# A change to a kernel

A Trainium2 kernel in raw Bass. Each change is traced through the code before it is run; then its result is given, and at the end why.

## The inputs

From the reference program:

~~~python
D_MODEL = 1024
BATCH = 1
SEQ = 512
DEPTH = 1
DEC_BATCH = 8
DEC_SEQ = 4
PAST_LEN = 2048
PAGE_SIZE = 128
HEAD_DIM = 64
NSA_HEADS = 8
NSA_KV_HEADS = 2
NSA_REP = NSA_HEADS // NSA_KV_HEADS
CMP_STRIDE = 16
CMP_BLOCK = 2 * CMP_STRIDE
CMP_HIDDEN = 2 * HEAD_DIM
SEL_BLOCK = 64
SEL_TOPN = 16
NSA_WINDOW = 512
NSA_QBLOCK = 64
DIL_HEADS = 4
DIL_CONFIGS = ((128, 1), (512, 4), (2048, 16))
N_DIL = 3
DIL_QBLOCK = 128
ROPE_THETA = 500000.0
ROPE_DIM = HEAD_DIM // 4
N_GROUPS = 4
EXPERTS_PER_GROUP = 8
N_EXPERTS = N_GROUPS * EXPERTS_PER_GROUP
EXPERT_TOPK = 2
EXPERT_FF = 256
MOE_BLOCK = 128
RMS_EPS = 1e-6
NSA_Q_DIM = NSA_HEADS * HEAD_DIM
NSA_KV_DIM = NSA_KV_HEADS * HEAD_DIM
DIL_DIM = DIL_HEADS * HEAD_DIM
SPLIT_POINTS = (NSA_Q_DIM,
                NSA_Q_DIM + 6 * NSA_KV_DIM,
                NSA_Q_DIM + 6 * NSA_KV_DIM + 3 * NSA_HEADS,
                NSA_Q_DIM + 6 * NSA_KV_DIM + 3 * NSA_HEADS + 3 * N_DIL * DIL_DIM)
~~~

The reference program's inputs, by name, type and shape:

~~~text
x_prompt: float32 [1, 512, 1024]
x_sample: float32 [8, 4, 1024]
cache_nsa_paged: float32 [1, 160, 128, 4, 2, 64]
cache_nsa_win: float32 [1, 8, 512, 2, 2, 64]
cache_dil_w128: float32 [1, 8, 128, 2, 4, 64]
cache_dil_w512: float32 [1, 8, 512, 2, 4, 64]
cache_dil_w2048: float32 [1, 8, 2048, 2, 4, 64]
page_table: int32 [8, 16]
norm_mix: float32 [1, 1024]
w_in: float32 [1, 1024, 5656]
cmp_pe_k: float32 [1, 32, 64]
cmp_w1_k: float32 [1, 2048, 128]
cmp_w2_k: float32 [1, 128, 64]
cmp_pe_v: float32 [1, 32, 64]
cmp_w1_v: float32 [1, 2048, 128]
cmp_w2_v: float32 [1, 128, 64]
w_branch_nsa: float32 [1, 512, 1024]
w_branch_dil: float32 [1, 256, 1024]
w_out: float32 [1, 1024, 1024]
norm_ffn: float32 [1, 1024]
router_grp_w: float32 [1, 1024, 4]
router_grp_b: float32 [1, 4]
router_exp_w: float32 [1, 1024, 32]
router_exp_b: float32 [1, 32]
expert_w_up: float32 [1, 32, 1024, 512]
expert_w_down: float32 [1, 32, 256, 1024]
norm_final: float32 [1024]
~~~

## The kernel

This version passes the check below. Parts that the changes do not touch are left out, as marked.

~~~python
import concourse.bass as bass
from concourse import mybir
from contextlib import ExitStack
import numpy as np
F32, I32, BF16 = mybir.dt.float32, mybir.dt.int32, mybir.dt.bfloat16
ALU, ACT, AX = mybir.AluOpType, mybir.ActivationFunctionType, mybir.AxisListType
P = 128
D = 1024
KD = D // P
TP, BS, SS = 512, 8, 4
TS = BS * SS
T = TP + TS
NT = TP // P
ROWS = [P] * NT + [TS]
HD, NH, KVH, REP = 64, 8, 2, 4
DH = 4
PAST, PAGE, NPAGE = 2048, 128, 16
STRIDE, CBLK = 16, 32
NCH = PAST // STRIDE
NCH_P = TP // STRIDE
QD, KVD, GD, DD = NH * HD, KVH * HD, 3 * NH, DH * HD
# ... lines 22 to 28 left out
HALF = 8
EPS = 1e-6
NEG = -1e30
FLOOR = -1e29
# ... lines 33 to 39 stand in the diff
MAXTURNS = -(-MAXBLK // PER_TURN)
MAXBLK = MAXTURNS * PER_TURN
MAXOVER = MAXBLK - NE
RING = 3
FIXED = NE // 2 - 2
SLOTS = MAXBLK * BLK
SCALE = HD ** -0.5
# ... lines 47 to 53 left out
    _c += _n
# ... lines 55 to 61 stand in the diff
def col_q(g):
# ... lines 63 to 65 left out
class Link:
    def __init__(self, eng, sem, base=None):
        self.eng, self.sem, self.base, self.n = eng, sem, base, 0
    def __call__(self, ins):
        self.n += 1
        ins.then_inc(self.sem, 1)
        if self.base is None:
            self.eng.wait_ge(self.sem, self.n)
        else:
            self.eng.wait_ge(self.sem, self.base + self.n + CREDIT)
# ... lines 76 to 86 left out
def bc(ap, axis, shape):
    return ap.unsqueeze(axis).to_broadcast(shape)
class Program:
    def __init__(self, nc, ins, consts, outs, ctx):
        self.nc, self.i, self.c, self.o, self.ctx = nc, ins, consts, outs, ctx
        self.uncredited = []
        self.used = []
    def sb(self, ctx, name, shape, dt=F32):
        return ctx.enter_context(self.nc.sbuf_tensor(name, shape, dt))
    def place_at(self, name, shape, dt=F32, skip=0):
        return self.nc.alloc_sbuf_tensor_at(name, shape, dt, offset=-(-self.nc.sbuf_base // 32) * 32 + skip)
    def parts_place(self, name, shape, skip=0):
        return self.place_at(name, shape, F32R, skip)
    def ps(self, ctx, name, shape):
        return ctx.enter_context(self.nc.psum_tensor(name, shape, F32))
    def sem(self, name):
        self.used.append(self.nc.alloc_semaphore(name=name))
        return self.used[-1]
# ... lines 105 to 109 left out
            def _(sp):
                sp.nop()
# ... lines 112 to 117 left out
            def _(sp):
                for s in self.uncredited:
                    sp.sem_inc(s, CREDIT)
        self.uncredited = []
    def norm_transpose(self, tag, xt, h, sq, gain, s_x, s_gain, hT, h_store=None, on_sync=None, on_pool=None,
                       s_ident=None, split=None):
# ... lines 124 to 163 left out
                def _(pool):
                    if on_pool is not None:
                        on_pool(pool)
# ... lines 167 to 272 left out
                def _(act):
                    with act.Fori(0, TURNS) as i:
                        for u in range(2):
                            copies(act, 0, act.copy, s_act, u, i)
                    copies(act, 0, act.copy, s_act, 0, TURNS)
                @block.gpsimd
                def _(pool):
                    self.bias_steps[0](pool)
# ... lines 281 to 331 left out
                    def put(dst, src):
                        self.n_rows_out += 1
                        sp.dma_start(dst, src).then_inc(self.s_rows_out, 16)
# ... lines 335 to 477 left out
        s_x = [self.sem(f"x_loaded{t}") for t in range(NT + 1)]
        s_id, s_gain, s_eps = self.sem("identity_loaded"), self.sem("gain_loaded"), self.sem("eps_and_zeros_ready")
# ... lines 480 to 485 left out
            def _(sp):
                for t in range(NT + 1):
                    sp.dma_start(rows[:ROWS[t], t, 0:D], self.x_src[t]).then_inc(s_x[t], 16)
            @block.scalar
            def _(act):
                act.dma_start(gain, self.i["norm_mix"][0].partition_broadcast(P)).then_inc(s_gain, 16)
                act.dma_start(self.ident[:, :], self.c["ident"]).then_inc(s_id, 16)
            @block.vector
            def _(dve):
                dve.memset(self.eps[:, :], EPS).then_inc(s_eps, 1)
                dve.memset(self.w2k[:, :, :], 0.0).then_inc(s_eps, 1)
# ... lines 497 to 555 left out
    def r(self, name):
        a, n = R_AT[name]
        return self.rs[:, a:a + n]
# ... lines 559 to 561 left out
    def compress_buffers(self, s, tag, n, tp, hp, kp, s_tp, s_ev, tp_per=8, ev_per=4):
# ... lines 563 to 565 left out
        b["s_h"] = [self.lsem(f"{tag}_hidden_summed{j}") for j in range(4)]
# ... lines 567 to 573 left out
        def transposes(kg):
            src_ready(kg)
            for half in range(2):
                pe.wait_ge(b["s_ev"][half], e0 + kg + CREDIT)
                for jj in range(4):
                    ins = pe.transpose(b["tp"][half][:, jj * n:(jj + 1) * n], src(kg, 4 * half + jj),
                                       self.ident[:n, :n])
                ins.then_inc(b["s_tp"], 1)
# ... lines 582 to 1077 left out
                def _(pe):
                    for c in range(C):
                        if c >= 2:
                            pe.wait_ge(s_ev, c - 1)
                        for t in range(NT):
                            ins = pe.transpose(tp[:, c % 2, t * P:(t + 1) * P], o_tok[:, t, c * P:(c + 1) * P], self.ident[:, :])
                        ins.then_inc(s_tp, 1)
                @block.vector
                def _(dve):
                    dve.wait_ge(self.s_pages, 8 * 16)
                    dve.tensor_scalar(ix[:, 1, :], ix[:, 0, :], float(PAGE // STRIDE), self.k("chunk_in_page"),
                                      ALU.mult, ALU.add).then_inc(s_ix, 1)
                    for c in range(C):
                        dve.wait_ge(s_tp, c + 1)
                        dve.tensor_copy(oT[:, c, 0:TP], tp[:, c % 2, :]).then_inc(s_ev, 1)
    def dilated_buffers(self):
        at = (self.nc.sbuf_top - 4 * 4 * SS * 2 * DD) // 32 * 32
# ... lines 1095 to 1124 left out
                def _(sp):
                    self.load_group1(sp, 0)
# ... lines 1127 to 1189 left out
                def _(pool):
                    pool.tensor_copy(self.vnew[:, 0:KVD], rows[:TS, t, C_VS:C_VS + KVD]).then_inc(s_vn, 1)
                    pool.tensor_copy(self.vnew[:, KVD:2 * KVD], rows[:TS, t, C_VW:C_VW + KVD]).then_inc(s_vn, 1)
                    for g in range(3):
                        c = col_q(g) + 2 * DD
                        pool.tensor_copy(self.vnew[:, 2 * KVD + g * DD:2 * KVD + (g + 1) * DD],
                                         rows[:TS, t, c:c + DD]).then_inc(s_vn, 1)
# ... lines 1197 to 1416 left out
    def sample_nsa(self, oT):
# ... lines 1418 to 1421 left out
        NB = PAST // 64
# ... lines 1423 to 1637 left out
                        link(dve.tensor_tensor(big[:, 1, :], big[:, 1, :], k("before"), ALU.mult))
# ... lines 1639 to 1672 left out
    def mix_places(self):
        at = -(-self.nc.sbuf_base // 32) * 32
        places = []
# ... lines 1676 to 1679 left out
    def load_w_up(self, sp, wu, slot, e):
        up = self.i["expert_w_up"][0]
        for u in range(2):
            sp.dma_start(wu[slot][:, u], up[bass.ds(e[u], 1)].rearrange("o (p k) f -> p (o k) f", p=P)).then_inc(self.s_wu[slot], 16)
    def load_w_down(self, sp, wd, slot, e):
# ... lines 1685 to 1700 stand in the diff
            s_r = [self.sem(f"mx_{name}_gated") for name in ("nsa", "dil")]
            s_v = self.sem("mx_mixed")
            s_wo = self.sem("mx_w_out_loaded")
            s_x = self.sem("mx_x_loaded")
# ... lines 1705 to 1715 stand in the diff
# ... lines 1716 to 1724 left out
                    sp.dma_start(wo[:, :, :], self.i["w_out"][0].rearrange("(k p) c -> p k c", p=P)).then_inc(s_wo, 16)
                    for t in range(NT + 1):
# ... lines 1727 to 1743 stand in the diff
                        if m % HK == 0:
                            pe.wait_ge(s_w[m // HK], 32)
                        for p, (c0, n) in enumerate(products):
                            if m >= 2:
                                pe.wait_ge(s_r[p], m - 1)
                            for half in range(2):
                                for k in range(n):
# ... lines 1751 to 1774 stand in the diff
                        if m > 0:
                            dve.wait_ge(s_v, m)
# ... lines 1777 to 1781 left out
# ... lines 1782 to 1800 stand in the diff
        gh = sb("g_onehot", [P, NTT, NG])
        ge = sb("group_logits", [P, NTT, NG, EPG])
        e8 = sb("e_logits", [P, NTT, EPG])
# ... lines 1804 to 1863 stand in the diff
                    act.activation(gx[:, :, :], gx[:, :, :], ACT.Exp).then_inc(s_e, 1)
                    act.wait_ge(s_sub, 2)
                    act.activation(sc[:, 5, :], sc[:, 5, :], ACT.Exp).then_inc(s_e, 1)
                @block.vector
                def _(dve):
                    link = Link(dve, s_d)
                    tt, ts, red = dve.tensor_tensor, dve.tensor_scalar, dve.tensor_reduce
                    def first_of_max(onehot, value, top, cand, order, n):
                        sh = [P, NTT, n]
                        link(red(top, value, AX.X, ALU.max))
                        link(tt(cand, value, bc(top, 2, sh), ALU.is_equal))
# ... lines 1875 to 1883 stand in the diff
                    link(tt(ge[:, :, :, :], lg[:, :, NG:L].rearrange("p t (g e) -> p t g e", g=NG),
# ... lines 1885 to 1887 left out
                    link(dve.scalar_tensor_tensor(e8[:, :, :], eh[:, 0], NEG, e8[:, :, :], ALU.mult, ALU.add))
# ... lines 1889 to 1900 stand in the diff
                    link(tt(sc[:, 4, :], sc[:, 4, :], sc[:, 3, :], ALU.mult))
                    link(dve.reciprocal(wt[:, 0, :], sc[:, 4, :]))
# ... lines 1903 to 1911 stand in the diff
                    link(red(st[:, :], sq[:, :, :], AX.X, ALU.add))
                    tt(en[:, :], st[:, :], nb[:, :], ALU.add)
                    link(dve.scalar_tensor_tensor(fs[:, :], st[:, :], float(BLK), r("over_slot"), ALU.mult, ALU.add))
                    link(tt(over[:, :, :], over[:, :, :], bc(fs[:, :], 1, [P, NTT, NE]), ALU.mult))
                    link(tt(posn[:, :, :], posn[:, :, :], over[:, :, :], ALU.add))
# ... lines 1917 to 1923 stand in the diff
                    link(tt(tf[:, :], r("block_no")[0:1, 0:MAXOVER:PER_TURN], en[0:1, NE - 1:NE].to_broadcast([1, MAXOVER // PER_TURN]), ALU.is_lt))
                    link(red(tn[:, :], tf[:, :], AX.X, ALU.add))
                    link(ts(tn[:, :], tn[:, :], 1.0, None, ALU.add))
# ... lines 1927 to 1949 stand in the diff
            tp = self.ps(s, "ex_tp", [P, 2, 512])
# ... lines 1951 to 1961 stand in the diff
# ... lines 1962 to 1968 left out
            s_y = [self.sem(f"ex_y_stored{q}") for q in range(2)]
# ... lines 1970 to 1976 left out
            with nc.Block() as block:
# ... lines 1978 to 2005 left out
                def _(pool):
# ... lines 2007 to 2012 left out
                    def scatter(pair, rows):
# ... lines 2014 to 2018 left out
                        pool.indirect_dma_start(self.y_d, bass.IndirectOffsetOnAxis(ap=rows, axis=0), ys[:, q, :], None,
                                                bounds_check=2 * T - 1, oob_is_err=False).then_inc(s_y[q], 16)
                    def gather_counted(pair):
# ... lines 2022 to 2024 left out
                        pool.tensor_copy(ix[:, q, :], table[:, bass.ds(p, 1), :].rearrange("p o x -> p (o x)")).then_inc(s_ix, 1)
# ... lines 2026 to 2028 left out
                    def scatter_counted(pair):
                        p, q, k, slot, use = pair
                        pool.wait_ge(s_y[q], 16 * k + 16)
                        pool.nop(nofuse=True)
                        pool.tensor_copy(iy[:, q, :], table[:, bass.ds(p, 1), :].rearrange("p o x -> p (o x)")).then_inc(s_iy, 1)
                        pool.wait_ge(s_iy, p - FIXED + 3 + CREDIT)
# ... lines 2035 to 2048 stand in the diff
                            gather(fixed(p + 4), table[:, p + 4, 0:1])
# ... lines 2050 to 2055 left out
                    for q in range(2):
                        pool.wait_ge(s_y[q], 16 * m + 16 * (FIXED // 2) + 16)
# ... lines 2058 to 2158 left out
                def _(dve):
                    def gate(pair):
                        p, q, k, slot, use = pair
                        dve.wait_ge(s_sl, p + 1 + CREDIT)
                        dve.tensor_tensor(ac[:, q, :], sl[:, q, :], up_ps[:, q, FF:2 * FF], ALU.mult).then_inc(s_ac, 1)
                    def copy_h(pair):
                        p, q, k, slot, use = pair
                        dve.wait_ge(s_t0, p + 1 + CREDIT)
                        dve.tensor_copy(hT[:, q, 0:4, :], half_h[0]).then_inc(s_hd, 1)
                    def copy_y(pair):
                        p, q, k, slot, use = pair
# ... lines 2170 to 2176 stand in the diff
                        if p + 1 < FIXED:
# ... lines 2178 to 2190 left out
    def finish(self, x2, wt):
# ... lines 2192 to 2194 left out
        with ExitStack() as s:
            yg = self.sb(s, "fi_y", [P, NT + 1, 2, D])
            gain = self.sb(s, "fi_gain", [P, D])
            sq = self.sb(s, "fi_sq", [P, D])
            ms = self.sb(s, "fi_ms", [P, 2, NT + 1])
# ... lines 2200 to 2207 left out
                    def norm(t):
                        n = ROWS[t]
                        dve.wait_ge(s_r, t + 1)
                        link(dve.reciprocal(ms[:n, 1, t:t + 1], ms[:n, 0, t:t + 1]))
                        dve.scalar_tensor_tensor(x2[:n, t, :], x2[:n, t, :], ms[:n, 1, t:t + 1], gain[:n, :],
                                                 ALU.mult, ALU.mult).then_inc(s_o, 1)
# ... lines 2214 to 2258 left out
    def put(name, parts):
        a, n = MASK_AT[name]
        masks[:, a:a + n] = np.concatenate(parts, 1)
# ... lines 2262 to 2271 left out
    def put(name, a):
        c, n = K_AT[name]
        out[:a.shape[0], c:c + n] = a.reshape(a.shape[0], n)
# ... lines 2275 to 2282 left out
    tok_d = seq * SS + step_d
    put("row_tok", tok[:, None] == np.arange(16)[None])
    put("row_tok_d", (tok_d[:, None] == np.arange(16)[None]) & used[:, None])
    tt = np.arange(TS)[:, None, None]
# ... lines 2287 to 2306 left out
def route_constants():
    out = np.zeros((P, R_WIDTH), np.float32)
    def put(name, a):
        c, n = R_AT[name]
        out[:, c:c + n] = a
    r = np.arange(P)[:, None]
    put("g_order", NG - np.arange(NG)[None])
# ... lines 2314 to 2320 stand in the diff
    put("e_no", np.arange(NE)[None])
# ... lines 2322 to 2325 left out
def decoder_layer(nc, ins, consts, outs):
    with ExitStack() as ctx:
        p = Program(nc, ins, consts, outs, ctx)
# ... lines 2329 to 2335 stand in the diff
        p.n_rows_out = 0
        p.ident = p.sb(ctx, "ident", [P, P])
        p.eps = p.sb(ctx, "eps", [P, 1])
# ... lines 2339 to 2346 stand in the diff
        sample_place = p.sb(sample, "sample_place", [P, max(2 * KD * WCH, K_WIDTH + 4 * P + 8 * TS + 4 * KVD + 3 * DD)])
        at = 0
# ... lines 2349 to 2373 left out
        QR = (NT + 1) * QD
        w_upper = p.parts_place("w_in_upper", [P, 2, KD, WCH])
        p.merge_w_upper = p.parts_place("merge_w_upper", [P, MERGE_RING, KD, P], skip=4 * QR)
        place = p.sb(rows_life, "qrot_and_o_tok", [P, QR + NT * (QD + DD)])
# ... lines 2378 to 2381 left out
        with ExitStack() as source:
            pc_src = p.sb(source, "prompt_cmp_source", [NCH_P, 4, STRIDE, HD])
            hT = p.sb(source, "hT_upper", [P, KD, T], F32R)
            with ExitStack() as s:
# ... lines 2386 to 2388 left out
                s_w, s_x, s_gain, beside, tables_loaded = p.first_loads(rows, gain, w)
                split = (hT_rest, lambda t: rows[:, t, 0:KD * ROWS[t]].rearrange("p (k r) -> p k r", k=KD))
                p.norm_transpose("mix", rows[:, :, 0:D], rows[:, :, D:2 * D], rows[:, 2, 2 * D:3 * D], gain,
                                 s_x, s_gain, hT, split=split, **beside)
# ... lines 2393 to 2405 left out
        sample.close()
# ... lines 2407 to 2438 stand in the diff
    ("nsa_rows_prompt", (1, 1, TP, 4, KVH, HD)), ("nsa_rows_sample", (1, BS, SS, 4, KVH, HD)),
# ... lines 2440 to 2452 left out
    arrays, ins, consts, outs = {}, {}, {}, {}
# ... lines 2454 to 2456 left out
        ins[name] = nc.dram_tensor(f"in_{name}", a.shape, mybir.dt.from_np(a.dtype), kind="ExternalInput").ap()
# ... lines 2458 to 2466 left out
~~~

## The check

Each version is built for the chip and then run in the instruction-level simulator with its race detector on. The run must end, and the outputs must be finite and agree with the reference within bounds. A version can fail by a data race, a semaphore race, a deadlock, NaN or inf, wrong values, a read of memory that it has not written, or a refusal by the build. The simulator fills memory that was never written with NaN and refuses most reads of bytes that still belong to an earlier tile.

## Change 1, to the kernel above

~~~diff
--- before.py
+++ after.py
@@ -33,7 +33,7 @@
 NG, EPG, NE, FF = 4, 8, 32, 256
 BLK = 64
 PER_TURN = 4
-NOBODY = 1 << 20
+NOBODY = 1 << 12
 MAXOVER = (2 * T - 1) // BLK
 MAXBLK = NE + MAXOVER
 MINTURNS = NE // PER_TURN
@@ -55,7 +55,8 @@
 K_WIDTH = _c
 R_AT, _c = {}, 0
 for _name, _n in (("g_order", NG), ("e_order", EPG), ("is_token", NT + 1), ("token_id", 4 * (NT + 1)), ("ones", P), ("earlier", P),
-                  ("e_before", NE * NE), ("block_no", MAXOVER), ("e_no", NE), ("e_slot", NE), ("over_slot", NE)):
+                  ("e_before", NE * NE), ("block_no", MAXOVER), ("e_no", NE), ("e_slot", NE), ("over_slot", NE),
+                  ("limits", 8), ("block_from", MAXBLK + 1), ("place", BLK)):
     R_AT[_name] = (_c, _n)
     _c += _n
 R_WIDTH = _c
@@ -1685,16 +1686,21 @@
         down = self.i["expert_w_down"][0]
         for u in range(2):
             sp.dma_start(wd[slot][:, u], down[bass.ds(e[u], 1)].rearrange("o (p c) f -> p (o c) f", p=P)).then_inc(self.s_wd[slot], 16)
-    def mix(self, oT, x2, gain, places, wu, wd):
+    def mix(self, oT, x2, gain, places, wu, wd, h2T, h2, sq, lg):
         nc = self.nc
         HT = T // 2
         HK = KD // 2
+        QT = D // 4
+        L = NG + NE
+        LAST = 2 * NT
         products = [(0, 4), (4, 2)]
         with ExitStack() as s:
             w, sg, pr = places
             mixT = self.sb(s, "mx_mixT", [P, KD, T])
             wo = self.sb(s, "mx_w_out", [P, KD, D])
+            ms = self.sb(s, "ffn_ms", [P, 2, NT + 1])
             ps = self.ps(s, "mx_ps", [P, 8, 512])
+            logits = ps[:, 3, 0:(NT + 1) * L].rearrange("p (t l) -> p t l", l=L)
             s_w = [self.sem(f"mx_branch_w_loaded{h}") for h in range(2)]
             s_g = [self.sem(f"mx_gates_loaded{h}") for h in range(2)]
             s_p = [self.sem(f"mx_{name}_summed") for name in ("nsa", "dil")]
@@ -1705,11 +1711,21 @@
             s_mt = self.sem("mx_residual_summed")
             s_xr = self.sem("mx_x2_ready")
             s_gain = self.sem("ffn_gain_loaded")
-            self.s_router = self.sem("router_inputs_loaded")
-            s_z = self.sem("no_token_ready")
-            self.s_zs = self.sem("slots_cleared")
+            s_router = self.sem("router_inputs_loaded")
+            s_sq, s_rms = self.sem("ffn_squares_summed"), self.sem("ffn_rms_ready")
+            s_h = self.sem("ffn_h_ready")
+            s_st = [self.sem(f"ffn_h_stored{j}") for j in range(3)]
+            s_tp = self.sem("ffn_transposed")
+            s_ev = [self.sem("ffn_hT_by_dve"), self.sem("ffn_hT_by_act")]
+            s_pad = self.sem("ffn_hT_padded")
+            s_l = self.sem("rt_logits_summed")
+            s_dve = self.sem("ffn_dve_chain")
+            self.s_hz = self.sem("ex_h_zeroed")
+            self.s_rb = self.sem("rt_ones_and_earlier_cast")
             self.s_wu = [self.sem(f"ex_w_up_loaded{pair}") for pair in range(RING)]
             self.s_wd = [self.sem(f"ex_w_down_loaded{pair}") for pair in range(RING)]
+            def turned(t, half):
+                return ps[:, 4 + 2 * (t % 2) + half, :].rearrange("p (a r) -> p a r", a=4)
             with nc.Block() as block:
                 @block.sync
                 def _(sp):
@@ -1727,17 +1743,25 @@
                         sp.dma_start(x2[:ROWS[t], t, :], self.x_src[t]).then_inc(s_x, 16)
                     sp.dma_start(gain[:, :], self.i["norm_ffn"][0].partition_broadcast(P)).then_inc(s_gain, 16)
                     wr, bias = self.wr, self.router_bias
-                    sp.dma_start(wr[:, :, 0:NG], self.i["router_grp_w"][0].rearrange("(k p) g -> p k g", p=P)).then_inc(self.s_router, 16)
-                    sp.dma_start(wr[:, :, NG:NG + NE], self.i["router_exp_w"][0].rearrange("(k p) g -> p k g", p=P)).then_inc(self.s_router, 16)
-                    sp.dma_start(bias[:, 0:NG], self.i["router_grp_b"][0].partition_broadcast(P)).then_inc(self.s_router, 16)
-                    sp.dma_start(bias[:, NG:NG + NE], self.i["router_exp_b"][0].partition_broadcast(P)).then_inc(self.s_router, 16)
-                    sp.dma_start(self.rs[:, :], self.c["route"]).then_inc(self.s_router, 16)
-                    sp.wait_ge(s_z, 1)
-                    sp.dma_start(self.tok_d.rearrange("(p c) o -> p (c o)", p=P), self.no_token[:, :]).then_inc(self.s_zs, 16)
+                    sp.dma_start(wr[:, :, 0:NG], self.i["router_grp_w"][0].rearrange("(k p) g -> p k g", p=P)).then_inc(s_router, 16)
+                    sp.dma_start(wr[:, :, NG:NG + NE], self.i["router_exp_w"][0].rearrange("(k p) g -> p k g", p=P)).then_inc(s_router, 16)
+                    sp.dma_start(bias[:, 0:NG], self.i["router_grp_b"][0].partition_broadcast(P)).then_inc(s_router, 16)
+                    sp.dma_start(bias[:, NG:NG + NE], self.i["router_exp_b"][0].partition_broadcast(P)).then_inc(s_router, 16)
+                    sp.dma_start(self.rs[:, :], self.c["route"]).then_inc(s_router, 16)
                     sp.wait_ge(s_v, KD)
-                    for pair in range(2):
-                        self.load_w_up(sp, wu, pair, (2 * pair, 2 * pair + 1))
-                        self.load_w_down(sp, wd, pair, (2 * pair, 2 * pair + 1))
+                    self.load_w_up(sp, wu, 0, (0, 1))
+                    self.load_w_down(sp, wd, 0, (0, 1))
+                    for t in range(NT + 1):
+                        sp.wait_ge(s_h, t + 1)
+                        sp.dma_start(self.h2_d[t * P:t * P + ROWS[t], :], h2[:ROWS[t], t % 3, :]).then_inc(s_st[t % 3], 16)
+                    for j in range(3):
+                        sp.wait_ge(s_st[j], 16 * (NT // 3 + (j <= NT % 3)))
+                    sp.wait_ge(s_mt, LAST + 1)
+                    self.load_w_up(sp, wu, 2, (4, 5))
+                    self.load_w_down(sp, wd, 2, (4, 5))
+                    sp.wait_ge(s_l, 1)
+                    self.load_w_up(sp, wu, 1, (2, 3))
+                    self.load_w_down(sp, wd, 1, (2, 3))
                 @block.tensor
                 def _(pe):
                     for m in range(KD):
@@ -1751,24 +1775,89 @@
                                     ins = pe.matmul(ps[:, 4 * (m % 2) + 2 * p + half, 0:HT], w[:, c0 + k, m * P:(m + 1) * P],
                                                     oT[:, c0 + k, half * HT:(half + 1) * HT], start=k == 0, stop=k == n - 1)
                             ins.then_inc(s_p[p], 1)
+                    def residual(n):
+                        t, half = divmod(n, 2)
+                        if n >= 3:
+                            pe.wait_ge(s_xr, n - 2)
+                        for k in range(KD):
+                            if n == 0:
+                                pe.wait_ge(s_v, k + 1)
+                            if n < LAST:
+                                ins = pe.matmul(ps[:, n % 3, :], mixT[:, k, t * P:(t + 1) * P],
+                                                wo[:, k, half * 512:(half + 1) * 512], start=k == 0, stop=k == KD - 1)
+                                continue
+                            for j in range(4):
+                                ins = pe.matmul(ps[32 * j:32 * j + 32, n % 3, 0:QT], mixT[:, k, TP:T],
+                                                wo[:, k, j * QT:(j + 1) * QT], start=k == 0, stop=k == KD - 1)
+                        ins.then_inc(s_mt, 1)
+                    def transposes(t):
+                        n = ROWS[t]
+                        pe.wait_ge(s_h, t + 1)
+                        if t >= 2:
+                            pe.wait_ge(s_ev[0], t - 1)
+                            pe.wait_ge(s_ev[1], t - 1)
+                        for k in range(KD):
+                            ins = pe.transpose(turned(t, k // 4)[:, k % 4, :n], h2[:n, t % 3, k * P:(k + 1) * P], self.ident[:n, :n])
+                            if k % 4 == 3:
+                                ins.then_inc(s_tp, 1)
+                    def router(t):
+                        pe.wait_ge(s_ev[0], t + 1)
+                        pe.wait_ge(s_ev[1], t + 1)
+                        for k in range(KD):
+                            ins = pe.matmul(logits[:, t, :], h2T[:, k, t * P:(t + 1) * P], self.wr[:, k, :], start=k == 0, stop=k == KD - 1)
+                        return ins
                     pe.wait_ge(s_wo, 16)
                     pe.wait_ge(s_r[0], KD)
                     pe.wait_ge(s_r[1], KD)
-                    for n in range(2 * (NT + 1)):
-                        t, half = divmod(n, 2)
-                        if n >= 8:
-                            pe.wait_ge(s_xr, n - 7)
-                        for k in range(KD):
-                            if n == 0:
-                                pe.wait_ge(s_v, k + 1)
-                            ins = pe.matmul(ps[:ROWS[t], n % 8, :], mixT[:, k, t * P:t * P + ROWS[t]],
-                                            wo[:, k, half * 512:(half + 1) * 512], start=k == 0, stop=k == KD - 1)
-                        ins.then_inc(s_mt, 1)
+                    for t in range(NT):
+                        residual(2 * t)
+                        if t > 0:
+                            transposes(t - 1)
+                        residual(2 * t + 1)
+                        if t == 1:
+                            pe.wait_ge(s_router, 80)
+                        if t > 0:
+                            router(t - 1)
+                    residual(LAST)
+                    transposes(NT - 1)
+                    router(NT - 1)
+                    transposes(NT)
+                    pe.wait_ge(s_pad, 1)
+                    router(NT).then_inc(s_l, 1)
                 @block.gpsimd
                 def _(pool):
-                    pool.memset(self.no_token[:, :], NOBODY).then_inc(s_z, 1)
+                    pool.wait_ge(s_v, KD)
+                    pool.memset(h2T[:, :, T:(NT + 1) * P], 0.0).then_inc(s_pad, 1)
+                    pool.memset(self.ex_h[:, :, :], 0.0).then_inc(self.s_hz, 1)
+                    pool.wait_ge(s_router, 80)
+                    pool.tensor_copy(self.ones_earlier[:, :], self.rs[:, R_AT["ones"][0]:R_AT["ones"][0] + 2 * P]).then_inc(self.s_rb, 1)
+                @block.scalar
+                def _(act):
+                    def rms(t):
+                        n = ROWS[t]
+                        act.wait_ge(s_xr, min(2 * t + 2, LAST + 1))
+                        if t == 0:
+                            act.wait_ge(s_v, KD)
+                        else:
+                            act.wait_ge(s_sq, t)
+                        act.activation(sq[:n, :], x2[:n, t, :], ACT.Square, accum_out=ms[:n, 0, t:t + 1]).then_inc(s_sq, 1)
+                        act.wait_ge(s_sq, t + 1)
+                        act.activation(ms[:n, 0, t:t + 1], ms[:n, 0, t:t + 1], ACT.Sqrt, bias=self.eps[:n, :],
+                                       scale=1.0 / D).then_inc(s_rms, 1)
+                    def copy_hT(t):
+                        n = ROWS[t]
+                        act.wait_ge(s_tp, 2 * t + 2)
+                        act.copy(h2T[:, 4:8, t * P:t * P + n], turned(t, 1)[:, :, :n]).then_inc(s_ev[1], 1)
+                    rms(0)
+                    for t in range(1, NT):
+                        copy_hT(t - 1)
+                        rms(t)
+                    rms(NT)
+                    copy_hT(NT - 1)
+                    copy_hT(NT)
                 @block.vector
                 def _(dve):
+                    link = Link(dve, s_dve)
                     for m in range(KD):
                         if m % HK == 0:
                             dve.wait_ge(s_g[m // HK], 32)
@@ -1782,19 +1871,51 @@
                         for p in range(2):
                             dve.wait_ge(s_r[p], m + 1)
                         dve.tensor_tensor(mixT[:, m, :], pr[:, 0, :], pr[:, 1, :], ALU.add).then_inc(s_v, 1)
-                    dve.wait_ge(s_x, 16 * (NT + 1))
-                    for n in range(2 * (NT + 1)):
+                    def add(n):
                         t, half = divmod(n, 2)
                         dve.wait_ge(s_mt, n + 1)
-                        part = x2[:ROWS[t], t, half * 512:(half + 1) * 512]
-                        dve.tensor_tensor(part, ps[:ROWS[t], n % 8, :], part, ALU.add).then_inc(s_xr, 1)
-            return s_gain
-    def route_tiles(self, s):
+                        if n < LAST:
+                            part = x2[:, t, half * 512:(half + 1) * 512]
+                            dve.tensor_tensor(part, ps[:, n % 3, :], part, ALU.add).then_inc(s_xr, 1)
+                            return
+                        for j in range(4):
+                            part = x2[:TS, t, j * QT:(j + 1) * QT]
+                            ins = dve.tensor_tensor(part, ps[32 * j:32 * j + 32, n % 3, 0:QT], part, ALU.add)
+                        ins.then_inc(s_xr, 1)
+                    def norm(t):
+                        n = ROWS[t]
+                        dve.wait_ge(s_rms, t + 1)
+                        link(dve.reciprocal(ms[:n, 1, t:t + 1], ms[:n, 0, t:t + 1]))
+                        if t >= 3:
+                            dve.wait_ge(s_st[t % 3], 16 * (t // 3))
+                        dve.scalar_tensor_tensor(h2[:n, t % 3, :], x2[:n, t, :], ms[:n, 1, t:t + 1], gain[:n, :],
+                                                 ALU.mult, ALU.mult).then_inc(s_h, 1)
+                    def copy_hT(t):
+                        n = ROWS[t]
+                        dve.wait_ge(s_tp, 2 * t + 1)
+                        dve.tensor_copy(h2T[:, 0:4, t * P:t * P + n], turned(t, 0)[:, :, :n]).then_inc(s_ev[0], 1)
+                    dve.wait_ge(s_x, 16 * (NT + 1))
+                    dve.wait_ge(s_gain, 16)
+                    for t in range(NT):
+                        add(2 * t)
+                        if t > 0:
+                            copy_hT(t - 1)
+                        add(2 * t + 1)
+                        if t == 0:
+                            dve.wait_ge(s_v, KD)
+                        norm(t)
+                    add(LAST)
+                    copy_hT(NT - 1)
+                    norm(NT)
+                    copy_hT(NT)
+                    dve.wait_ge(s_router, 80)
+                    dve.wait_ge(s_l, 1)
+                    dve.tensor_tensor(lg[:, :, :], logits, bc(self.router_bias[:, :], 1, [P, NT + 1, L]), ALU.add)
+    def route_tiles(self, s, lg):
         NTT = NT + 1
         L = NG + NE
         def sb(name, shape, dt=F32):
             return self.sb(s, "rt_" + name, shape, dt)
-        lg = sb("logits", [P, NTT, L])
         gx = sb("g_exp", [P, NTT, NG])
         sc = sb("scalars", [P, 8, NTT])
         gc = sb("g_cand", [P, NTT, NG])
@@ -1804,60 +1925,65 @@
         ec = sb("e_cand", [P, NTT, EPG])
         eh = sb("e_onehot", [P, 2, NTT, EPG])
         oh = sb("onehot", [P, 2, NTT, NE])
-        both = sb("both", [P, NTT, NE])
+        both = sb("both", [P, NTT, NE], BF16)
         cnt = sb("count", [P, NE])
         nb = sb("blocks", [P, NE])
-        sq = sb("before", [P, NE, NE])
+        before = sb("before", [P, NE * NE])
+        sq = before[:, :].rearrange("p (e f) -> p e f", e=NE)
+        wid = before[:, 0:4 * NTT * MAXBLK].rearrange("p (n x b) -> p n x b", n=2 * NTT, x=2)
+        lm = sb("limits_passed", [P, NE, 8])
+        reaches = sb("slot_reaches_block", [P, MAXOVER * NE])
+        ge2 = reaches[:, 0:2 * NTT * (MAXBLK + 1)].rearrange("p (n b) -> p n b", n=2 * NTT)
+        be = reaches[0:1, :].rearrange("p (n e) -> p n e", n=MAXOVER)
+        bo = sb("block_onehot", [P, 2 * NTT, MAXBLK])
+        bn = sb("block_of_slot", [P, 2 * NTT])
+        po = sb("place_onehot", [P, 2 * NTT, BLK])
         st = sb("start", [P, NE])
         fs = sb("over_from", [P, NE])
         en = sb("end", [P, NE])
         posn = sb("slot", [P, NTT, NE])
         over = sb("over", [P, NTT, NE])
         df = sb("dest_f", [P, 2, NTT])
-        be = sb("block_expert_f", [1, MAXOVER, NE])
         bf = sb("block_expert_s", [1, MAXOVER])
         tf = sb("turns_f", [1, MAXOVER // PER_TURN])
         tn = sb("turns_n", [1, 1])
-        return lg, gx, sc, gc, gh, ge, e8, ec, eh, oh, both, cnt, nb, sq, st, fs, en, posn, over, df, be, bf, tf, tn
-    def route(self, tiles, h2T, wt, dest, blk, turns, wu, wd):
+        return lg, gx, sc, gc, gh, ge, e8, ec, eh, oh, both, cnt, nb, sq, lm, ge2, bo, bn, po, wid, st, fs, en, posn, over, df, be, bf, tf, tn
+    def route(self, tiles, wt, blk, turns):
         nc = self.nc
         r = self.r
         NTT = NT + 1
         L = NG + NE
         with ExitStack() as s:
             wr, bias = self.wr, self.router_bias
-            lg, gx, sc, gc, gh, ge, e8, ec, eh, oh, both, cnt, nb, sq, st, fs, en, posn, over, df, be, bf, tf, tn = tiles
-            ids = self.token_ids
-            ps = self.ps(s, "rt_logits_ps", [P, NTT, L])
+            lg, gx, sc, gc, gh, ge, e8, ec, eh, oh, both, cnt, nb, sq, lm, ge2, bo, bn, po, wid, st, fs, en, posn, over, df, be, bf, tf, tn = tiles
             pp = self.ps(s, "rt_pos_ps", [P, NTT + 1, NE])
-            s_l = self.sem("rt_logits_summed")
+            tb = self.ps(s, "rt_table_ps", [P, 2, MAXBLK // 2])
             s_d = self.sem("rt_dve_chain")
             s_sub = self.sem("rt_differences_ready")
             s_e = self.sem("rt_exp_done")
             s_oh = self.sem("rt_onehots_ready")
             s_pp = self.sem("rt_positions_summed")
-            s_ds = self.sem("rt_slots_ready")
-            self.s_sc = self.sem("tokens_scattered")
+            s_id = self.sem("rt_ids_placed")
+            s_tb = self.sem("rt_table_summed")
+            self.s_tab = self.sem("token_table_ready")
+            ones, earlier = self.ones_earlier[:, 0:P], self.ones_earlier[:, P:2 * P]
             with nc.Block() as block:
-                @block.sync
-                def _(sp):
-                    sp.wait_ge(s_l, 1)
-                    self.load_w_up(sp, wu, 2, (4, 5))
-                    self.load_w_down(sp, wd, 2, (4, 5))
                 @block.tensor
                 def _(pe):
-                    pe.wait_ge(self.s_router, 80)
-                    for t in range(NTT):
-                        for k in range(KD):
-                            ins = pe.matmul(ps[:, t, :], h2T[:, k, t * P:(t + 1) * P], wr[:, k, :], start=k == 0, stop=k == KD - 1)
-                    ins.then_inc(s_l, 1)
+                    pe.wait_ge(self.s_rb, 1)
                     pe.wait_ge(s_oh, 1)
                     for t in range(NTT + 1):
                         for u in range(min(t, NTT)):
-                            ins = pe.matmul(pp[:, t, :], r("ones"), both[:, u, :], start=u == 0, stop=t == NTT and u == NTT - 1)
+                            ins = pe.matmul(pp[:, t, :], ones, both[:, u, :], start=u == 0, stop=t == NTT and u == NTT - 1)
                         if t < NTT:
-                            ins = pe.matmul(pp[:, t, :], r("earlier"), both[:, t, :], start=t == 0, stop=True)
+                            ins = pe.matmul(pp[:, t, :], earlier, both[:, t, :], start=t == 0, stop=True)
                     ins.then_inc(s_pp, 1)
+                    pe.wait_ge(s_id, 1)
+                    for n in range(2 * NTT):
+                        for u in range(2):
+                            ins = pe.matmul(tb[u * BLK:(u + 1) * BLK, :, :], po[:, n, :], wid[:, n, :, u:MAXBLK:2],
+                                            start=n == 0, stop=n == 2 * NTT - 1)
+                    ins.then_inc(s_tb, 1)
                 @block.scalar
                 def _(act):
                     act.wait_ge(s_sub, 1)
@@ -1875,9 +2001,6 @@
                         link(tt(cand, cand, bc(order, 1, sh), ALU.mult))
                         link(red(sc[:, 7, :], cand, AX.X, ALU.max))
                         link(tt(onehot, cand, bc(sc[:, 7, :], 2, sh), ALU.is_equal))
-                    dve.tensor_copy(ids[:, :, :, :].rearrange("p t j x -> p (t j x)"), r("token_id")).then_inc(s_ds, 1)
-                    dve.wait_ge(s_l, 1)
-                    link(tt(lg[:, :, :], ps[:, :, :], bc(bias[:, :], 1, [P, NTT, L]), ALU.add))
                     g = lg[:, :, 0:NG]
                     first_of_max(gh[:, :, :], g, sc[:, 0, :], gc[:, :, :], r("g_order"), NG)
                     tt(gx[:, :, :], g, bc(sc[:, 0, :], 2, [P, NTT, NG]), ALU.subtract).then_inc(s_sub, 1)
@@ -1889,12 +2012,11 @@
                     first_of_max(eh[:, 1], e8[:, :, :], sc[:, 2, :], ec[:, :, :], r("e_order"), EPG)
                     tt(sc[:, 5, :], sc[:, 2, :], sc[:, 1, :], ALU.subtract).then_inc(s_sub, 1)
                     for j in range(2):
-                        for t in range(NTT):
-                            ins = tt(oh[:, j, t, :].rearrange("p (g e) -> p g e", g=NG), bc(gh[:, t, :], 2, [P, NG, EPG]),
-                                     bc(eh[:, j, t, :], 1, [P, NG, EPG]), ALU.mult)
+                        ins = tt(oh[:, j].rearrange("p t (g e) -> p t g e", g=NG), bc(gh[:, :, :], 3, [P, NTT, NG, EPG]),
+                                 bc(eh[:, j], 2, [P, NTT, NG, EPG]), ALU.mult)
                     link(ins)
-                    link(tt(both[:, :, :], oh[:, 0], oh[:, 1], ALU.add))
-                    tt(both[:, :, :], both[:, :, :], bc(r("is_token"), 2, [P, NTT, NE]), ALU.mult).then_inc(s_oh, 1)
+                    link(tt(posn[:, :, :], oh[:, 0], oh[:, 1], ALU.add))
+                    tt(both[:, :, :], posn[:, :, :], bc(r("is_token"), 2, [P, NTT, NE]), ALU.mult).then_inc(s_oh, 1)
                     dve.wait_ge(s_e, 2)
                     link(red(sc[:, 3, :], gx[:, :, :], AX.X, ALU.add))
                     link(ts(sc[:, 4, :], sc[:, 5, :], 1.0, None, ALU.add))
@@ -1903,9 +2025,8 @@
                     link(tt(wt[:, 1, :], wt[:, 0, :], sc[:, 5, :], ALU.mult))
                     dve.wait_ge(s_pp, 1)
                     link(dve.tensor_copy(cnt[:, :], pp[:, NTT, :]))
-                    link(ts(nb[:, :], cnt[:, :], BLK + 0.5, None, ALU.is_gt))
-                    for j in range(2, -(-T // BLK)):
-                        link(dve.scalar_tensor_tensor(nb[:, :], cnt[:, :], j * BLK + 0.5, nb[:, :], ALU.is_gt, ALU.add))
+                    link(tt(lm[:, :, :], bc(cnt[:, :], 2, [P, NE, 8]), bc(r("limits"), 1, [P, NE, 8]), ALU.is_gt))
+                    link(red(nb[:, :], lm[:, :, :], AX.X, ALU.add))
                     tt(posn[:, :, :], pp[:, 0:NTT, :], bc(r("e_slot"), 1, [P, NTT, NE]), ALU.add)
                     ts(over[:, :, :], pp[:, 0:NTT, :], BLK - 0.5, None, ALU.is_gt)
                     link(tt(sq[:, :, :], bc(nb[:, :], 1, [P, NE, NE]), r("e_before").rearrange("p (e f) -> p e f", e=NE), ALU.mult))
@@ -1917,7 +2038,18 @@
                     for j in range(2):
                         link(tt(oh[:, j], oh[:, j], posn[:, :, :], ALU.mult))
                         link(red(df[:, j, :], oh[:, j], AX.X, ALU.add))
-                    dve.tensor_copy(dest[:, :, :], df[:, :, :]).then_inc(s_ds, 1)
+                    slots = df[:, :, :].rearrange("p j t -> p (j t)")
+                    N2 = 2 * NTT
+                    link(tt(ge2[:, :, :], bc(slots, 2, [P, N2, MAXBLK + 1]), bc(r("block_from"), 1, [P, N2, MAXBLK + 1]), ALU.is_ge))
+                    tt(bo[:, :, :], ge2[:, :, 0:MAXBLK], ge2[:, :, 1:MAXBLK + 1], ALU.subtract)
+                    link(red(bn[:, :], ge2[:, :, 1:MAXBLK + 1], AX.X, ALU.add))
+                    link(dve.scalar_tensor_tensor(bn[:, :], bn[:, :], -float(BLK), slots, ALU.mult, ALU.add))
+                    tt(po[:, :, :], bc(bn[:, :], 2, [P, N2, BLK]), bc(r("place"), 1, [P, N2, BLK]), ALU.is_equal)
+                    ids = r("token_id").rearrange("p (t j x) -> p t j x", t=NTT, j=2)
+                    for j in range(2):
+                        half = slice(j * NTT, (j + 1) * NTT)
+                        ins = tt(wid[:, half], bc(bo[:, half], 2, [P, NTT, 2, MAXBLK]), bc(ids[:, :, j, :], 3, [P, NTT, 2, MAXBLK]), ALU.mult)
+                    ins.then_inc(s_id, 1)
                     link(tt(be[:, :, :], bc(en[0:1, :], 1, [1, MAXOVER, NE]), bc(r("block_no")[0:1, :], 2, [1, MAXOVER, NE]), ALU.is_le))
                     link(red(bf[:, :], be[:, :, :], AX.X, ALU.add))
                     link(ts(bf[:, :], bf[:, :], float(NE - 1), None, ALU.min))
@@ -1927,23 +2059,17 @@
                     dve.tensor_copy(blk[:, 0:NE], r("e_no")[0:1, :])
                     dve.tensor_copy(blk[:, NE:MAXBLK], bf[:, :])
                     dve.tensor_copy(turns[:, :], tn[:, :])
-                @block.gpsimd
-                def _(pool):
-                    pool.wait_ge(s_ds, 2)
-                    pool.wait_ge(self.s_zs, 16)
-                    for t in range(NT + 1):
-                        for j in range(2):
-                            pool.indirect_dma_start(self.tok_d, bass.IndirectOffsetOnAxis(ap=dest[:ROWS[t], j, t:t + 1], axis=0),
-                                                    self.token_ids[:ROWS[t], t, j, :], None).then_inc(self.s_sc, 16)
-    def experts(self, wu, wd, hT, aT, blk, turns):
+                    dve.wait_ge(s_tb, 1)
+                    ts(self.table[:, :, :].rearrange("p n x -> p x n"), tb[:, :, :], float(NOBODY), None, ALU.add).then_inc(self.s_tab, 1)
+    def experts(self, wu, wd, aT, blk, turns):
         nc = self.nc
         B = BLK
         sides = [slice(u * B, (u + 1) * B) for u in range(2)]
         with ExitStack() as s:
-            table = self.sb(s, "ex_token_table", [P, MAXBLK // 2, 2], I32)
+            hT = self.sb(s, "ex_hT", [P, 2, KD, P])
+            table, hg = self.table, self.ex_h
             ix = self.sb(s, "ex_tokens", [P, 2, 2], I32)
             iy = self.sb(s, "ex_places", [P, 2, 2], I32)
-            hg = self.sb(s, "ex_h", [P, 2, D])
             sl = self.sb(s, "ex_silu", [P, 2, FF])
             ac = self.sb(s, "ex_act", [P, 2, FF])
             ys = self.sb(s, "ex_y", [P, 2, D])
@@ -1951,11 +2077,9 @@
             up_ps = self.ps(s, "ex_up_ps", [P, 2, 512])
             tq = self.ps(s, "ex_tq", [P, 512])
             dn_ps = self.ps(s, "ex_down_ps", [P, 2, 512])
-            s_tab = self.sem("ex_token_table_loaded")
             s_ix = self.lsem("ex_tokens_copied")
             s_iy = self.lsem("ex_places_copied")
             s_hg = [self.sem(f"ex_h_gathered{q}") for q in range(2)]
-            s_hz = self.sem("ex_h_zeroed")
             s_t0 = self.lsem("ex_h_half_transposed")
             s_th = [self.lsem(f"ex_h_transposed{q}") for q in range(2)]
             s_hd, s_ha = self.lsem("ex_hT_by_dve"), self.lsem("ex_hT_by_act")
@@ -2035,14 +2159,12 @@
                         pool.nop(nofuse=True)
                         scatter(pair, iy[:, q, 1:2])
                     m = last_turns(pool)
-                    pool.wait_ge(self.s_sc, 2 * (NT + 1) * 16)
-                    pool.wait_ge(s_hz, 1)
-                    pool.dma_start(table[:, :, :], self.tok_d.rearrange("(n p) o -> p n o", p=P)).then_inc(s_tab, 16)
-                    pool.wait_ge(s_tab, 16)
+                    pool.wait_ge(self.s_hz, 1)
+                    pool.wait_ge(self.s_tab, 1)
                     for p in range(4):
                         gather(fixed(p), table[:, p, 0:1])
                     for q in range(2):
-                        pool.dma_start(iy[:, q, :], self.tok_d[P * q:P * q + P, :]).then_inc(s_y[q], 16)
+                        pool.dma_start(iy[:, q, :], self.c["route"][:, 0:2].bitcast(I32)).then_inc(s_y[q], 16)
                     for p in range(FIXED - 2):
                         scatter(fixed(p), table[:, p, 1:2])
                         if p + 4 < FIXED:
@@ -2170,7 +2292,6 @@
                         dve.wait_ge(s_dn[slot], use + CREDIT)
                         dve.wait_ge(s_y[q], 16 * k + 16)
                         dve.tensor_copy(ys[:, q, 512:D], dn_ps[:, 1, :]).then_inc(s_yd, 1)
-                    dve.memset(hg[:, :, :], 0.0).then_inc(s_hz, 1)
                     copy_h(fixed(0))
                     for p in range(FIXED):
                         gate(fixed(p))
@@ -2314,7 +2435,11 @@
     put("e_order", EPG - np.arange(EPG)[None])
     put("is_token", r + P * np.arange(NT + 1)[None] < T)
     token = r + P * np.arange(NT + 1)[None]
-    put("token_id", np.stack([token, 2 * token, token, 2 * token + 1], 2).reshape(P, -1))
+    ids = np.stack([token, 2 * token, token, 2 * token + 1], 2) - NOBODY
+    put("token_id", np.where(token[:, :, None] < T, ids, 0).reshape(P, -1))
+    put("limits", BLK * (np.arange(8)[None] + 1) + 0.5)
+    put("block_from", BLK * np.arange(MAXBLK + 1)[None])
+    put("place", np.arange(BLK)[None])
     put("ones", 1)
     put("earlier", r < np.arange(P)[None])
     put("e_before", (np.arange(NE)[None, :] < np.arange(NE)[:, None]).reshape(1, -1))
@@ -2329,7 +2454,6 @@
         p.merge_d = nc.dram_tensor("merge_gates_scratch", (2 * KD, P, T), F32).ap()
         p.h2_d = nc.dram_tensor("h2_scratch", (T, D), F32).ap()
         p.y_d = nc.dram_tensor("y_scratch", (2 * T, D), F32).ap()
-        p.tok_d = nc.dram_tensor("token_scratch", (SLOTS, 2), I32).ap()
         p.s_moved = nc.alloc_semaphore(name="caches_moved")
         p.n_moved = 4 * BS
         p.s_rows_out = p.sem("rows_stored")
@@ -2339,8 +2463,8 @@
         p.ones = p.sb(ctx, "ones", [P, 1])
         p.merge_w_rest = p.parts_place("merge_w_rest", [P, MERGE_RING, KD, P])
         p.merge_w = p.place_at("merge_w", [P, MERGE_RING, KD, P])
-        ex_hT = p.place_at("ex_hT", [P, 2, KD, P])
-        ex_aT = p.place_at("ex_actT", [P, 2, 2, P], skip=4 * 2 * KD * P)
+        p.ex_h = p.place_at("ex_h", [P, 2, D])
+        ex_aT = p.place_at("ex_actT", [P, 2, 2, P], skip=4 * 2 * D)
         oT = p.sb(ctx, "oT", [P, (QD + DD) // P, T])
         sample = ctx.enter_context(ExitStack())
         hT_rest = p.parts_place("hT_rest", [P, KD, T])
@@ -2407,32 +2531,31 @@
         p.clear_semaphores()
         x2 = p.sb(ctx, "x2", [P, NT + 1, D])
         wt = p.sb(ctx, "expert_weight", [P, 2, NT + 1])
-        dest = p.sb(ctx, "slot_of_token", [P, 2, NT + 1], I32)
         blk = p.sb(ctx, "block_expert", [1, MAXBLK], I32)
         turns = p.sb(ctx, "counted_turns", [1, 1], I32)
-        p.token_ids = p.sb(ctx, "token_ids", [P, NT + 1, 2, 2], I32)
+        p.table = p.sb(ctx, "token_table", [P, MAXBLK // 2, 2], I32)
+        p.ones_earlier = p.sb(ctx, "ones_and_earlier", [P, 2 * P], BF16)
         mixing = p.mix_places()
-        wu = [p.sb(ctx, f"ex_w_up{j}", [P, 2, KD, 2 * FF]) for j in range(2)]
-        wd = [p.sb(ctx, f"ex_w_down{j}", [P, 2, 2, D]) for j in range(2)]
+        wu, wd = [p.sb(ctx, "ex_w_up0", [P, 2, KD, 2 * FF])], [p.sb(ctx, "ex_w_down0", [P, 2, 2, D])]
+        h2T = p.place_at("h2T", [P, KD, (NT + 1) * P])
+        h2 = p.place_at("h2", [P, 3, D], skip=4 * KD * (NT + 1) * P)
+        squares = p.place_at("ffn_squares", [P, D], skip=4 * (KD * (NT + 1) * P + 3 * D))
+        wu.append(p.sb(ctx, "ex_w_up1", [P, 2, KD, 2 * FF]))
+        wd.append(p.sb(ctx, "ex_w_down1", [P, 2, 2, D]))
         with ExitStack() as s:
             p.rs = p.sb(s, "route_constants", [P, R_WIDTH])
             p.wr = p.sb(s, "router_w", [P, KD, NG + NE])
             p.router_bias = p.sb(s, "router_bias", [P, NG + NE])
-            p.no_token = p.sb(s, "no_token", [P, 2 * SLOTS // P], I32)
             gain = p.sb(s, "gain_ffn", [P, D])
-            s_gain = p.mix(oT, x2, gain, mixing, wu, wd)
-            tiles = p.route_tiles(s)
-            last = 4 * (2 * KD * 2 * FF + 2 * 2 * D)
-            at = (nc.sbuf_top - last) // 32 * 32
+            up, down = 4 * 2 * KD * 2 * FF, 4 * 2 * 2 * D
+            at = (nc.sbuf_top - up - down) // 32 * 32
             wu.append(nc.alloc_sbuf_tensor_at("ex_w_up2", [P, 2, KD, 2 * FF], F32, offset=at))
-            wd.append(nc.alloc_sbuf_tensor_at("ex_w_down2", [P, 2, 2, D], F32, offset=at + 4 * 2 * KD * 2 * FF))
-            h2T = p.sb(s, "h2T", [P, KD, (NT + 1) * P])
-            h2 = p.sb(s, "h2", [P, NT + 1, D])
-            squares = p.sb(s, "ffn_squares", [P, D])
-            p.norm_transpose("ffn", x2, h2, squares, gain, None, s_gain, h2T, h_store=p.h2_d,
-                             on_pool=lambda pool: pool.memset(h2T[:, :, T:(NT + 1) * P], 0.0))
-            p.route(tiles, h2T, wt, dest, blk, turns, wu, wd)
-        p.experts(wu, wd, ex_hT, ex_aT, blk, turns)
+            wd.append(nc.alloc_sbuf_tensor_at("ex_w_down2", [P, 2, 2, D], F32, offset=at + up))
+            lg = p.sb(s, "rt_logits", [P, NT + 1, NG + NE])
+            p.mix(oT, x2, gain, mixing, wu, wd, h2T, h2, squares, lg)
+            tiles = p.route_tiles(s, lg)
+            p.route(tiles, wt, blk, turns)
+        p.experts(wu, wd, ex_aT, blk, turns)
         p.finish(x2, wt)
 OUTS = [
     ("y_prompt", (1, TP, D)), ("y_sample", (BS, SS, D)),
~~~

### Trace

1. Hunks, in order.
   - Constants: `NOBODY` becomes 4096. `R_AT` gains `limits`, `block_from` and `place`.
   - `mix`: now also does the FFN norm, transposes and router. PSUM banks: 0-2 residual, 3 logits, 4-7 transposes. New semaphores include `s_h`, `s_st`, `s_tp`, `s_ev`, `s_pad`, `s_l`, `s_hz` and `s_rb`. Weight loads move.
   - `route_tiles` and `route`: bf16 `both`, aliased `before` and `reaches`, and a token table built by matmul in `tb` instead of a DRAM scatter.
   - `experts`: takes `self.table` and `self.ex_h`, allocates `hT` itself, and its first `iy` DMA reads `route`.
   - Constants function and layer body: ids minus `NOBODY`; `h2T`, `h2` and `squares` placed under `ex_w_up1`/`ex_w_down1`; `ex_w_up2` placed at the top before `mix`.

2. Residual banks. `residual(n)` writes bank n%3 and for n>=3 waits `s_xr >= n-2`. At n=3 it waits for 1, so add(0) has read bank 0. At n=8 it waits for 6, so add(5) has read bank 2. The branch products used all eight banks, but PE first waits for both `s_r` at KD. Closed.

3. The last residual has M=32 outputs at partitions 0, 32, 64 and 96, each with `start` at k==0, in one bank. Does one start clear another group's bits? The Trainium skill's PSUM page makes the zero region bank × written quadrant, and each group owns one quadrant. The DVE add takes one PSUM and one SBUF input, so the rule about two SBUF inputs in different quadrants does not apply. Closed.

4. Logits. Five groups go one after another into bank 3. `start` clears bits and not data, and earlier groups are already complete. DVE reads after `s_l`. Closed.

5. Transposes. t uses banks 4+2(t%2) and the next one. DVE waits `s_tp >= 2t+1` and ACT waits 2t+2. PE for t=2 waits both `s_ev >= 1`, and for t=4 waits 3. PE, DVE and ACT never hold one bank together.

6. `h2` has three slots. norm(3) rewrites slot 0. It waits `s_st[0] >= 16`, and DVE has already passed copy_hT(2) at `s_tp >= 5`, so transposes(0) (count 2) is over. norm(4) rewrites slot 1 after `s_tp >= 7` and `s_st[1] >= 16`. Final store waits are 32, 32, 16 for tiles {0,3}, {1,4}, {2}, which match.

7. Deadlock, by hand.
   - PE: res0, res1, res2, transposes(0) needing `s_h` 1. DVE: add0, add1, norm(0), where ACT's rms(0) needs `s_xr` 2. Then add2, copy_hT(0) and add3; PE's res3 needs only `s_xr` 1.
   - Middle, t=2: transposes(1) needs norm(1), which needs rms(1) at `s_xr` 4. add3 gives that, and its product precedes the wait.
   - End: residual(8) needs `s_xr` 6; transposes(3) needs norm(3). DVE then does add(8), copy_hT(3), norm(4). ACT does rms(4) at min(10,9)=9, then copy_hT(3). router(3), transposes(4) and router(4) follow.
   - The sp queue's earlier loads wait only on `s_v`. No cycle.

8. RAW on one engine. norm(t) reads `x2` written by DVE's own add. Its `s_rms` wait follows ACT's wait on `s_xr`, so the add is complete. `ms[:,1]` goes through `link`. ACT waits `s_sq` before each reuse of `sq` and before the Sqrt.

9. Placement under slot 1. `h2T` 20480 + `h2` 12288 + `squares` 4096 = 36864 bytes, inside 32768+16384 = 49152. The branch places may lie there too. DVE waits `s_v >= KD` before norm(0), ACT before its first Square, Pool before its memset. The slot 1 load waits `s_l`, after every store, transpose and router read. Closed.

10. Placement at the top, in bytes, with 32-byte padding, a 212992 top and `sample` and `rows_life` closed.
   - ident, eps, ones 576; oT to 13632; x2 to 34112; wt, blk, turns, table to 34592; ones_earlier to 35104; weight slots 0 and 1 to 133408.
   - rs is 1550 floats, to 139616; wr 140768; bias 140928; gain 145024; lg 145760; mixT 163168; wo 195936; ms after it.
   - `ex_w_up2` starts at 163840, so it covers most of `wo` and also `ms`. Can the load overwrite `ms` while norm(4) needs it? Before the load, sp passes `sp.wait_ge(s_h, t + 1)` for t=4, which is norm(4) itself, then `s_mt >= 9`. All readers of `ms`, `wo` and `mixT` are done. Closed.

11. Route tiles beside that in-flight load.
   - gx to oh 3008, both 320, cnt and nb 256, before 4096, lm 1024, reaches 2048, bo 1920, bn 64, po 2560, st/fs/en 384, posn and over 1280, df/bf/tf/tn 192: 17152.
   - 145760+17152 = 162912, which is 928 below 163840. Tight, but clear. The exact sbuf_top and starting base are not printed, so this margin is the main uncertainty.

12. `ex_h` lies on `oT` (8192 plus 2048 for aT, within 13056). Its memset waits `s_v >= KD`, after every branch matmul has read `oT`. Experts waits `s_hz`.

13. Aliases. `wid` uses 4·5·48 = 960 of 1024 and is written after the linked reduce of `sq`. `ge2` uses 10·49 = 490 of 512, and `be` overwrites it after the linked reduce that follows the `bo` subtraction. PE reads `wid` and `po`, not `ge2`.

14. Counts. `limits` has 8 values, 64.5 to 512.5. The old code had BLK+0.5 and j=2..8, also 8. `both` holds 0 or 1, exact in bf16, summed into fp32 PSUM. `ones` and `earlier` are adjacent in `R_AT`, so the 2P slice is right. Pool casts after `s_router` 80, and PE waits `s_rb`.

15. Table. A slot is 64·block+place, with block = 2·pair+u. `tb[u*64:...]` takes `wid[..., u:48:2]`, 24 pairs, so row u·64+place of pair equals the old row of `"(n p) o -> p n o"`. n is j·5+t in both `po` and `wid`. Padding tokens have id 0 and finite zero-padded logits, so they add nothing. Slots are unique for real tokens, so a sum is id−4096, exact; adding 4096 restores it, and empty slots give 4096, beyond 1087. The two u groups start in separate quadrants. `pp` is read before `s_id`, so even a shared bank would be ordered.

16. Unlinked `bo` before the linked `bn`, and unlinked `po` before `s_id`, rest on the strict FIFO that the Trainium skill's PSUM page gives VectorE. `wid` reads `bo` after two linked instructions.

17. Experts. `table` is guarded by `s_tab`. The dummy `iy` DMA reads written `route` bytes with a same-size bitcast, and keeps the first 16 on `s_y`. `h2_d` stores were awaited in `mix`. Hidden lines of `experts` cannot be checked for removed names.

18. Weighing: no fault was found. The riskiest access is the slot 2 load over `wo` and `ms`, closed by sp's `s_h` wait for tile 4; next is the 928-byte gap to the route tiles. The forecast is that the version passes.

Verdict before the run: it passes the check (chance of passing: 80 in 100).

### Result

The version passed the check. It also gave the right result on a Trainium2 chip.

## Why change 1 passed

A near version failed with a semaphore race:

~~~text
SemaphoreRace: DVE (I-7768) waits for semaphore $119 ffn_h_stored >= 16, which can be met by SP (I-7268) (incremented it to 16) and also by SP (I-7272) (incremented it to 48): on hardware the wait may pass after either.
~~~

From that version to this one (the hunks that bear on the fault; 2 others are left out):

~~~diff
--- before.py
+++ after.py
@@ -1714,5 +1714,6 @@
             s_router = self.sem("router_inputs_loaded")
             s_sq, s_rms = self.sem("ffn_squares_summed"), self.sem("ffn_rms_ready")
-            s_h, s_st = self.sem("ffn_h_ready"), self.sem("ffn_h_stored")
+            s_h = self.sem("ffn_h_ready")
+            s_st = [self.sem(f"ffn_h_stored{j}") for j in range(3)]
             s_tp = self.sem("ffn_transposed")
             s_ev = [self.sem("ffn_hT_by_dve"), self.sem("ffn_hT_by_act")]
@@ -1753,6 +1754,7 @@
                     for t in range(NT + 1):
                         sp.wait_ge(s_h, t + 1)
-                        sp.dma_start(self.h2_d[t * P:t * P + ROWS[t], :], h2[:ROWS[t], t % 3, :]).then_inc(s_st, 16)
-                    sp.wait_ge(s_st, 16 * (NT + 1))
+                        sp.dma_start(self.h2_d[t * P:t * P + ROWS[t], :], h2[:ROWS[t], t % 3, :]).then_inc(s_st[t % 3], 16)
+                    for j in range(3):
+                        sp.wait_ge(s_st[j], 16 * (NT // 3 + (j <= NT % 3)))
                     sp.wait_ge(s_mt, LAST + 1)
                     self.load_w_up(sp, wu, 2, (4, 5))
@@ -1886,5 +1888,5 @@
                         link(dve.reciprocal(ms[:n, 1, t:t + 1], ms[:n, 0, t:t + 1]))
                         if t >= 3:
-                            dve.wait_ge(s_st, 16 * (t - 2))
+                            dve.wait_ge(s_st[t % 3], 16 * (t // 3))
                         dve.scalar_tensor_tensor(h2[:n, t % 3, :], x2[:n, t, :], ms[:n, 1, t:t + 1], gain[:n, :],
                                                  ALU.mult, ALU.mult).then_inc(s_h, 1)
~~~

The easiest place to break is the reuse of a three-slot `h2` whose slots are still being stored to DRAM. `norm(3)` rewrites slot 0, which tile 0's store reads. It first meets `dve.wait_ge(s_st[t % 3], 16 * (t // 3))`, that is `s_st[0] >= 16`. Tile 3's store, the next one on that semaphore, needs `s_h >= 4`, which `norm(3)` itself raises. So only tile 0's store can meet the wait. `norm(4)` has the same protection on `s_st[1]`.

The near version counted all stores on one `s_st` and waited `16 * (t - 2)`, which is 16 at t=3. Stores 0, 1 and 2 can all be in flight then. The message names a wait for 16 and increments reaching 16 and 48, likely the stores of tiles 0 and 2. The rule comes from the message and from the Trainium skill's DMA page: completion is not FIFO per issuing engine, and two DMAs in flight that share a semaphore can fill each other's count. The wait could then pass while slot 0 was still being read.

The trace in hindsight. The forecast was right. Step 6 decided it: it gives each `h2` slot its own store count (`s_st[0] >= 16`, `s_st[1] >= 16`, final waits 32, 32, 16), though it did not say why one shared semaphore would fail. Steps 9 to 11 and 13 close the placement risks; their totals recount to 36864, 163840, 17152, a gap of 928, and 960 and 490 elements. Steps 10 and 11 assumed a 212992 top and an unseen starting base, step 9 left-out placement lines, and step 17 left-out lines of `experts`. The pass settles for the check the doubts about removed names and the `iy` DMA; it does not prove the exact 928-byte gap. Step 16 rests on FIFO order and, for the read of `bo` by `wid`, on the two linked instructions between them. The chip run gave the right result.

To carry over. When a ring of buffers is stored by DMA and then rewritten, check at each reuse wait which stores can be in flight on its semaphore; if a store that the wait does not count can raise it, and is ordered neither after the wait nor after the stores that the wait counts, the wait does not protect the slot. When tiles sit beside a placed buffer with a load in flight, add up their bytes.
